# A change to a kernel

A Trainium2 kernel in raw Bass. Each change is traced through the code before it is run; then its result is given, and at the end why.

## The inputs

From the reference program:

~~~python
D_MODEL = 1024
BATCH = 1
SEQ = 512
DEPTH = 1
HEAD_DIM = 64
N_ATTN_HEADS = 8
ATTN_WIDTH = N_ATTN_HEADS * HEAD_DIM
N_RWKV_HEADS = 8
RWKV_WIDTH = N_RWKV_HEADS * HEAD_DIM
MIX_WIDTH = ATTN_WIDTH + RWKV_WIDTH
RWKV_DECAY_LORA = 32
RWKV_AAA_LORA = 32
RWKV_GATE_LORA = 96
RWKV_SHIFT_WIDTH = 3 * RWKV_WIDTH + RWKV_DECAY_LORA + RWKV_AAA_LORA + RWKV_GATE_LORA
IN_PROJ_WIDTH = 3 * ATTN_WIDTH + RWKV_SHIFT_WIDTH
RWKV_DECAY_SCALE = math.exp(-0.5)
RWKV_GN_EPS = HEAD_DIM * 1e-5
MOBA_BLOCK = 256
MOBA_TOPK = 3
MOBA_QCHUNK = 32
N_EXPERTS = 32
TOP_K = 4
D_EXPERT = D_MODEL
SWIGLU_LIMIT = 7.0
SWIGLU_ALPHA = 1.702
MOE_BLOCK = 256
NORM_EPS = 1e-6
NEG_INF = -1e30
kernel_name = "hymba_moba_rwkv7_gptoss_moe_block"
_drawn_inputs = setup_inputs
def setup_inputs(seed: int = 0) -> dict:
    key = jax.random.key(seed)
    ks = jax.random.split(key, 32)
    L, D, E, F = DEPTH, D_MODEL, N_EXPERTS, D_EXPERT
    nrm = lambda k, shape, s: jax.random.normal(k, shape, jnp.float32) * s
    return {
        "x": nrm(ks[0], (BATCH, SEQ, D), 1.0),
        "norm_mix_g": 1.0 + nrm(ks[1], (L, D), 0.05),
        "w_in": nrm(ks[2], (L, D, IN_PROJ_WIDTH), D ** -0.5),
        "attn_norm_g": 1.0 + nrm(ks[3], (L, ATTN_WIDTH), 0.05),
        "rwkv_mu": jax.random.uniform(ks[4], (L, RWKV_SHIFT_WIDTH), jnp.float32),
        "rwkv_w0": nrm(ks[5], (L, RWKV_WIDTH), 0.5),
        "rwkv_w2": nrm(ks[6], (L, RWKV_DECAY_LORA, RWKV_WIDTH), 0.1),
        "rwkv_a0": nrm(ks[7], (L, RWKV_WIDTH), 0.1),
        "rwkv_a2": nrm(ks[8], (L, RWKV_AAA_LORA, RWKV_WIDTH), 0.1),
        "rwkv_g2": nrm(ks[9], (L, RWKV_GATE_LORA, RWKV_WIDTH), RWKV_GATE_LORA ** -0.5),
        "rwkv_k_k": 0.85 + nrm(ks[10], (L, RWKV_WIDTH), 0.05),
        "rwkv_k_a": 1.0 + nrm(ks[11], (L, RWKV_WIDTH), 0.05),
        "rwkv_r_k": nrm(ks[12], (L, N_RWKV_HEADS, HEAD_DIM), 0.1),
        "rwkv_ln_g": 1.0 + nrm(ks[13], (L, RWKV_WIDTH), 0.05),
        "rwkv_ln_b": nrm(ks[14], (L, RWKV_WIDTH), 0.01),
        "w_out": nrm(ks[15], (L, MIX_WIDTH, D), MIX_WIDTH ** -0.5),
        "norm_ffn_g": 1.0 + nrm(ks[16], (L, D), 0.05),
        "w_router": nrm(ks[17], (L, D, E), D ** -0.5),
        "b_router": nrm(ks[18], (L, E), 0.01),
        "moe_w_gate": nrm(ks[19], (L, E, D, F), D ** -0.5),
        "moe_b_gate": nrm(ks[20], (L, E, F), 0.01),
        "moe_w_up": nrm(ks[21], (L, E, D, F), D ** -0.5),
        "moe_b_up": nrm(ks[22], (L, E, F), 0.01),
        "moe_w_down": nrm(ks[23], (L, E, F, D), F ** -0.5),
        "moe_b_down": nrm(ks[24], (L, E, D), 0.01),
        "norm_final_g": 1.0 + nrm(ks[25], (D,), 0.05),
    }
def setup_inputs(seed=0):
    import zlib
    import numpy as np
    out = dict(_drawn_inputs(seed))
    spreads = {}
    factors = {'rwkv_k_k': 15.085,
     'rwkv_ln_b': 5.495,
     'b_router': 2.725,
     'moe_b_gate': 8.0,
     'moe_b_up': 22.06,
     'moe_b_down': 8.0}
    for name, (base, spread) in spreads.items():
        noise = np.random.default_rng([zlib.crc32(name.encode()), seed]).standard_normal(out[name].shape)
        drawn = base * np.exp(spread * noise) if base else spread * noise
        out[name] = __import__('jax').numpy.asarray(drawn.astype(out[name].dtype))
    for name, factor in factors.items():
        out[name] = (out[name] * factor).astype(out[name].dtype)
    return out
~~~

## The kernel

This version passes the check below. Parts that the changes do not touch are left out, as marked.

~~~python
import math
from contextlib import ExitStack
import concourse.bass as bass
from concourse import mybir
def hymba_block(nc, t_in, out):
    F32, F32R, BF16 = mybir.dt.float32, mybir.dt.float32r, mybir.dt.bfloat16
    I32, U32 = mybir.dt.int32, mybir.dt.uint32
    ALU = mybir.AluOpType
    ACT = mybir.ActivationFunctionType
    AXX = mybir.AxisListType.X
    ds = bass.ds
    P = 128
    D, SEQ, HD = 1024, 512, 64
    TT = SEQ // P
    KT = D // P
    HP = 4
    CH = 64
    NE, TOPK = 32, 4
    NB = SEQ * TOPK // P + NE
# ... lines 20 to 26 left out
    EPS, GN_EPS = 1e-6, HD * 1e-5
    LIMIT, ALPHA = 7.0, 1.702
    SKIP = 1.0e6
    NBT = NB + 2
# ... lines 31 to 33 left out
    w_in_v = t_in["w_in"][0].rearrange("(p k) n -> p k n", k=KT)
    w_out_v = t_in["w_out"][0].rearrange("(c p) n -> p c n", p=P)
    wg_v = t_in["moe_w_gate"].rearrange("l e (p k) f -> (l e) p (k f)", k=KT)
    wu_v = t_in["moe_w_up"].rearrange("l e (p k) f -> (l e) p (k f)", k=KT)
    wd_v = t_in["moe_w_down"].rearrange("l e (p k) f -> (l e) p (k f)", k=KT)
# ... lines 39 to 43 left out
    with ctx:
        pair = [ctx.enter_context(nc.psum_tensor(f"banks{2 * i}_{2 * i + 1}", [P, 1024], F32)) for i in range(4)]
        bank = [pair[i // 2][:, (i % 2) * 512:(i % 2) * 512 + 512] for i in range(8)]
        H = sb("residual", [P, TT, D])
        biasb = sb("expert_bias_parts", [96, 3, D], BF16)
        ident = sb("ident", [P, P])
        ss = sb("sum_squares", [P, 3 * TT])
        rms = sb("rms_scale", [P, 3 * TT])
# ... lines 52 to 55 left out
        w_rout = sb("w_router", [P, KT, NE])
        triu = sb("tri_strict", [P, P], BF16)
        ones_b = sb("ones_b", [P, P], BF16)
        iotaB = sb("iota_blocks", [P, NBT])
        iotaR = sb("iota_rows", [P, P])
        pair_ids = sb("pair_ids", [P, 3, TT * TOPK])
        lane32 = sb("lane_mod_32", [P, 1])
        blk_exp = sb("block_expert", [P, NBT], I32)
        n_blk = sb("n_blocks", [P, 2], I32)
        expsel = sb("expert_selector", [96, NBT], BF16)
        idx_x = sb("slot_token", [P, NBT], I32)
        idx_y = sb("slot_pair", [P, NBT], I32)
        gates = sb("gates", [P, TT, TOPK])
# ... lines 69 to 75 left out
        g_mix = sb("norm_mix_g", [P, KT], scope=pre)
# ... lines 77 to 94 left out
        xs = sb("x_scaled", [P, 2, D], scope=pre)
# ... lines 96 to 101 left out
        xnh = sb("xn_hi", [P, KT, 512], F32R, scope=a_scope)
        xnl = sb("xn_lo", [P, KT, 512], F32R, scope=a_scope)
        XR = sb("x_unshifted", [P, 2, 513], scope=a_scope)
        DF = sb("x_shift_diff", [P, 2, 512], scope=a_scope)
        bias_raw = sb("expert_bias_words", [96, D], scope=a_scope)
# ... lines 107 to 152 left out
        AsT, Xi, XiT, Pm = (H[:, k, :].rearrange("p (j h t) -> p j h t", j=2, h=HP) for k in range(4))
# ... lines 154 to 164 left out
        g_ffn = sb("norm_ffn_g", [P, D])
# ... lines 166 to 169 left out
        XN2 = sb("xn2", [P, TT, D], scope=rt)
        X2T = sb("xn2_T", [P, KT, 512], scope=rt)
# ... lines 172 to 175 left out
        OH = sb("onehot", [P, TT, TOPK, NE], scope=rt)
# ... lines 177 to 182 left out
        bend = sb("block_end", [P, NE], scope=rt)
        bst = sb("slot_start", [P, NE], scope=rt)
        rank = sb("slot_of_expert", [P, TT, NE], scope=rt)
        dtmp = sb("dest_parts", [P, TT, TOPK, NE], scope=rt)
        dest = sb("dest", [P, TT * TOPK], scope=rt)
        destb = sb("dest_block", [P, TT * TOPK], scope=rt)
        destr = sb("dest_row", [P, TT * TOPK], scope=rt)
        dcmp = sb("dest_cmp", [P, TT * TOPK, NBT], scope=rt)
        iotaBx = sb("iota_128_blocks", [P, NBT], scope=rt)
        ohR = sb("onehot_row", [P, TT * TOPK, P], BF16, scope=rt)
        rhsv = sb("pair_value", [P, 3, TT * TOPK, NBT], BF16, scope=rt)
        ecmp = sb("expert_cmp", [P, NBT, NE], scope=rt)
        bef = sb("block_expert_f", [P, NBT], scope=rt)
        slotv = sb("slot_value", [P, 2, NBT], scope=rt)
        skipv = sb("slot_skip", [P, NBT], scope=rt)
        rt.close()
        mo = ctx.enter_context(ExitStack())
        XB = sb("x_block", [P, 2, D], scope=mo)
        xbh = [sb(f"x_block_T_hi{q}", [P, KT, P], F32R, scope=mo) for q in range(2)]
        xbl = [sb(f"x_block_T_lo{q}", [P, KT, P], F32R, scope=mo) for q in range(2)]
# ... lines 203 to 205 left out
        GT = sb("gate_act", [P, D], scope=mo)
        SG = sb("gate_sigmoid", [P, D], scope=mo)
        UP = sb("up_act", [P, D], scope=mo)
        HB = sb("h_block", [P, D], scope=mo)
        hbh = sb("h_block_T_hi", [P, KT, P], F32R, scope=mo)
        hbl = sb("h_block_T_lo", [P, KT, P], F32R, scope=mo)
        YB = sb("y_block", [P, D], scope=mo)
        YG = raw2[:, 0:2 * TOPK, :].rearrange("p (a k) d -> p a k d", a=2)
        g_fin = sb("norm_final_g", [P, D], scope=mo)
        FO = XB
        xn2_d = nc.dram_tensor("xn2_rows", (SEQ, D), F32, kind="Internal").ap()
        y_d = nc.dram_tensor("y_pair_rows", (SEQ * TOPK, D), F32, kind="Internal").ap()
        sems = {}
        def S(name):
            if name not in sems:
                sems[name] = ctx.enter_context(nc.semaphore(name))
            return sems[name]
# ... lines 223 to 225 left out
            def link(self, ins):
                self.n += 1
                ins.then_inc(self.sem, 1)
                self.eng.wait_ge(self.sem, self.base + self.n)
        hi_done, lo_done, w_used = S("hi_done"), S("lo_done"), S("weights_used")
        class Ring:
# ... lines 232 to 236 left out
            def load(self, sp, n, k, src, view=None):
                if not isinstance(n, int) or n >= self.start + self.nraw:
                    sp.wait_ge(lo_done, n - (self.nraw - 1))
                dst = self.raw[:, k % self.nraw, :]
                sp.dma_start(dst if view is None else view(dst), src).then_inc(self.landed[k % self.nraw], 16)
# ... lines 242 to 267 left out
        def bc(ap, shape, axis):
            return ap.unsqueeze(axis).to_broadcast(shape)
        eye4 = bc(ident[:, :], [P, HP, P], 1)
# ... lines 271 to 276 left out
        def _(sp):
            for tt in range(TT):
                sp.dma_start(H[:, tt, :], x_d[tt * P:(tt + 1) * P, :]).then_inc(S("x_in"), 16)
            for n in range(IN_CH):
                if n < 24:
                    g, q = n // 4, n % 4
                    ring.load(sp, n, n, w_in_v[:, 2 * q:2 * q + 2, 512 * g:512 * g + 512],
                               lambda r: r.rearrange("p (k n) -> p k n", k=2))
                else:
                    q = n - 24
                    ring.load(sp, n, n, w_in_v[:, 4 * q:4 * q + 4, 3072:3232],
                               lambda r: r[:, 0:640].rearrange("p (k n) -> p k n", k=4))
            for c in range(OUT_CH):
                ring.load(sp, IN_CH + c, IN_CH + c, w_out_v[:, c, :])
            sp.wait_ge(S("state_written"), 2 * TT + 1)
            sp.wait_ge(S("rwkv_out"), TT + 1)
            for tt in range(TT):
                sp.dma_start(H[:, tt, :], x_d[tt * P:(tt + 1) * P, :]).then_inc(S("x_in"), 16)
            sp.wait_ge(S("mix_added"), 8)
            sp.dma_start(g_ffn[:, :], t_in["norm_ffn_g"][0].partition_broadcast(P)).then_inc(S("g_ffn_in"), 16)
            for c in range(12):
                xring.load(sp, MOE0 + c, c, (wg_v if c < 8 else wu_v)[0, :, (c % 8) * C:(c % 8 + 1) * C])
            for tt in range(TT):
                sp.wait_ge(S("xn2_ok"), tt + 1)
                sp.dma_start(xn2_d[tt * P:(tt + 1) * P, :], XN2[:, tt, :]).then_inc(S("xn2_stored"), 16)
            def chunk_src(w, e, c):
                return w[ds(e, 1), :, c * C:(c + 1) * C].rearrange("o p n -> (o p) n")
            for c in range(12, 16):
                xring.load(sp, MOE0 + c, c, wu_v[0, :, (c % 8) * C:(c % 8 + 1) * C])
            sp.wait_ge(S("tables_ok"), 1)
            nb = sp.value_load(n_blk[0:1, 0:1], min_val=NE, max_val=NB - 1)
            last_blk = sp.value_load(n_blk[0:1, 1:2], min_val=NE - 1, max_val=NB - 2)
            def block_loads(i, final=False):
                first = isinstance(i, int) and i == 0
                e = sp.value_load(blk_exp[0:1, ds(i, 1)], min_val=0, max_val=NE - 1)
                base = MOE0 + 8 + i * PER
                work = [] if first else [(wu_v, e)]
                if not final:
                    work.append((wg_v, sp.value_load(blk_exp[0:1, ds(i + 1, 1)], min_val=0, max_val=NE - 1)))
                work.append((wd_v, e))
                for k, (w, ex) in enumerate(work, 1 if first else 0):
                    for c in range(8):
                        xring.load(sp, base + (8 * k + c), 8 + 8 * k + c, chunk_src(w, ex, c))
            block_loads(0)
            block_loads(1)
            with sp.Fori(0, (NB - 2) // 2) as it:
                for q in range(2):
                    i = it * 2 + (2 + q)
                    with sp.If(i < last_blk):
                        block_loads(i)
                    with sp.If(i == last_blk):
                        block_loads(i, final=True)
            sp.dma_start(g_fin[:, :], t_in["norm_final_g"].partition_broadcast(P)).then_inc(S("g_fin_in"), 16)
            sp.wait_ge(S("y_stored"), nb * 16)
# ... lines 331 to 339 stand in the diff
                if tt < TT - 2:
                    sp.wait_ge(S("out_stored"), 16 * (tt + 1))
                    sp.sem_inc(S("final_free"), 1)
            sp.wait_ge(S("out_stored"), 16 * TT)
            sp.wait_ge(S("xn2_stored"), 16 * TT)
        @block.gpsimd
        def _(pool):
            ch = Chain(pool, "pool_chain")
            pool.memset(par_rows[:, :], 0.0).then_inc(S("param_rows_zero"), 1)
            pool.memset(XR[:, :, 0:1], 0.0).then_inc(S("zero_columns"), 1)
# ... lines 350 to 361 left out
            keep(mask_iu, mask_iu[:, :], [[1, P]], 0, -1, ALU.is_ge)
            pool.wait_ge(S("ms_ok"), 1)
            pool.tensor_tensor(rms[:, 0:4], ss[:, 0:4], neghalf[:, :].to_broadcast([P, 4]), ALU.pow)\
                .then_inc(S("rms_ok"), 1)
            ch.link(pool.memset(lvl[:, :, :], 1.0))
            for l in range(6):
                b = 1 << l
                v = lvl[:, l, :].rearrange("p (q h r) -> p q h r", h=2, r=b)
                keep(lvl, v, [[-2 * b, P // (2 * b)], [-1000, 2], [0, b]], -b, 1, ALU.is_ge)
                keep(lvl, v, [[2 * b, P // (2 * b)], [0, 2], [0, b]], 2 * b - 1, -1, ALU.is_ge)
            ch.link(pool.memset(lvl0T[:, :], 1.0))
            keep(lvl0T, lvl0T[:, :].rearrange("p (q h) -> p q h", h=2), [[-2, 64], [-1000, 2]], 1000, 1, ALU.is_equal)
            ch.link(pool.iota(dist[:, :], [[1, 512]], base=-384, channel_multiplier=-1,
                              allow_small_or_imprecise_dtypes=True))
            keep(dist, dist[:, :], [[-1, 512]], 384, 1, ALU.is_ge, -1.0e30)
# ... lines 377 to 380 left out
            keep(sel_T, sel_T[:, :], [[1, 512]], 0, -HD, ALU.is_ge)
            keep(sel_T, sel_T[:, :], [[-1, 512]], HD - 1, HD, ALU.is_ge)
            pool.memset(ones_b[:, :], 1.0)
            pool.iota(iota32[:, :], [[1, NE]], base=0, channel_multiplier=0, allow_small_or_imprecise_dtypes=True)
            pool.iota(iotaB[:, :], [[1, NBT]], base=0, channel_multiplier=0, allow_small_or_imprecise_dtypes=True)
# ... lines 386 to 391 left out
            for q in range(4):
                ch.link(pool.iota(lane32[32 * q:32 * q + 32, :], [[0, 1]], base=0, channel_multiplier=1,
# ... lines 394 to 396 left out
            pool.sem_inc(S("consts_ok"), 1)
# ... lines 398 to 411 left out
            for i in range(14):
                rows = (64, 96)[i - 12] if i >= 12 else P
# ... lines 414 to 416 left out
                pool.tensor_tensor(DF[0:rows, i % 2, :], XR[0:rows, i % 2, 0:512], XR[0:rows, i % 2, 1:513],
# ... lines 418 to 424 left out
            for h in range(HP):
                pool.wait_ge(S("sig_ok"), HP + h + 1)
                pool.wait_ge(S("kk_sq"), h + 1)
                ch.link(pool.tensor_scalar(T1[:, h % 2, :], AV[:, h, :], par[:, KA_ + h:KA_ + h + 1],
                                           one_m_ka[:, h:h + 1], ALU.mult, ALU.add))
                ch.link(pool.tensor_tensor(KX[:, h, :], KX[:, h, :], T1[:, h % 2, :], ALU.mult))
            pool.sem_inc(S("keys_ok"), 1)
# ... lines 432 to 439 left out
            def stage_bonus(tt):
                lc.base, lc.n = tt * 1, 0
                lc.link(pool.tensor_tensor(BP[:, :, :], tiles(RX[:, :, :], tt), tiles(KX[:, :, :], tt), ALU.mult))
                pool.tensor_tensor(BP[:, :, :], BP[:, :, :], bc(RKP, [P, HP, P], 2), ALU.mult)\
# ... lines 444 to 447 left out
            def add_identity(tt):
                pool.wait_ge(S("map_masked"), tt + 1)
                for c in range(2):
                    ins = pool.tensor_tensor(MTm[:, c], MTm[:, c], eye4, ALU.add)
# ... lines 452 to 459 left out
                stage_bonus(tt + 1)
                add_identity(tt)
                pool.wait_ge(S("r2_ok"), tt + 1)
                stage_r(tt + 1)
            add_identity(TT - 1)
            for h in range(HP):
                pool.wait_ge(S("gn_sq"), h + 1)
                pool.wait_ge(S("gate_out"), h + 1)
                pool.tensor_tensor(RX[:, h, :], RX[:, h, :], GG[:, h, :], ALU.mult).then_inc(S("gn_scaled"), 1)
# ... lines 469 to 481 stand in the diff
                ic.link(pool.tensor_copy(now_x[q][:, :], idx_x[:, ds(j, 1)]))
                pool.sem_inc(S("index_ready"), 1)
                pool.indirect_dma_start(
                    out=XB[:, q, :], out_offset=None, in_=xn2_d,
                    in_offset=bass.IndirectOffsetOnAxis(ap=now_x[q][:, :].bitcast(U32), axis=0),
                    bounds_check=last_x, oob_is_err=False).then_inc(S(f"xb_in{q}"), 16)
            def scatter(j, links):
                if not (isinstance(j, int) and j == 0):
                    pool.wait_ge(S("y_stored"), j * 16)
                ic.base, ic.n = links, 0
                ic.link(pool.tensor_copy(now_y[:, :], idx_y[:, ds(j, 1)]))
                pool.sem_inc(S("index_ready"), 1)
                pool.indirect_dma_start(
                    out=y_d, out_offset=bass.IndirectOffsetOnAxis(ap=now_y[:, :].bitcast(U32), axis=0),
                    in_=YB[:, :], in_offset=None,
                    bounds_check=last_y, oob_is_err=False).then_inc(S("y_stored"), 16)
            def select(j):
# ... lines 499 to 505 stand in the diff
            def block_pool(i, q, prev):
                glu(i)
                pool.wait_ge(S("up_down_bias"), i + 1)
                pool.wait_ge(S("xT_ps"), i + 1)
                select(i + 1)
                gather(i + 2, q, 2 if prev is None else i * 2 + 1)
                if prev is not None:
                    pool.wait_ge(S("y_act"), i)
                    scatter(prev, i * 2 + 2)
            block_pool(0, 0, None)
            block_pool(1, 1, 0)
            with pool.Fori(0, (NB - 2) // 2) as it:
                for q in range(2):
                    i = it * 2 + (2 + q)
                    with pool.If(i < last_blk):
                        block_pool(i, q, it * 2 + (1 + q))
                    with pool.If(i == last_blk):
                        glu(i)
                        pool.wait_ge(S("y_act"), i)
                        scatter(it * 2 + (1 + q), i * 2 + 1)
            pool.wait_ge(S("y_act"), nb)
            scatter(last_blk, nb * 2)
            pool.wait_ge(S("y_stored"), nb * 16)
# ... lines 529 to 537 stand in the diff
                ins = act.activation(xbh[q][:, 4 * b:4 * b + 4, :].rearrange("p k t -> p (k t)"), bank[6 + b], ACT.Copy)
            ins.then_inc(S("xT_hi"), 1)
        def y_act(act, i, prev, short=0):
            act.wait_ge(w_used, i * PER + (MOE0 + 8 - short))
            if not (isinstance(prev, int) and prev == 0):
                act.wait_ge(S("y_stored"), prev * 16)
            act.activation(YB[:, :], pair[2][:, :], ACT.Copy).then_inc(S("y_act"), 1)
        def block_act(act, i, q, prev, final=False):
            base = MOE0 + 8 + i * PER
            def hi(k):
# ... lines 548 to 558 left out
            if not final:
                xT_hi(act, i + 1, 1 - q)
# ... lines 561 to 569 left out
        def _(act):
            act.dma_start(g_mix[:, :], t_in["norm_mix_g"][0].rearrange("(p k) -> p k", k=KT)).then_inc(S("params_in"), 16)
            act.wait_ge(S("x_in"), 64)
            for tt in range(TT):
                ins = act.activation(pair[tt][:, :], H[:, tt, :], ACT.Square, accum_out=ss[:, tt:tt + 1])
            ins.then_inc(S("squares_ok"), 1)
# ... lines 576 to 578 left out
            act.dma_start(w_rout[:, :, :], t_in["w_router"][0].rearrange("(p k) e -> p k e", k=KT))\
# ... lines 580 to 595 left out
            for k in range(KT):
                act.activation(xnh[:, k, :], bank[k], ACT.Copy, scale=g_mix[:, k:k + 1]).then_inc(S("xnh_ok"), 1)
            for g in range(7):
# ... lines 599 to 609 left out
                elif g >= 3:
                    for c in range(4 if g < 6 else 2):
                        i = 4 * (g - 3) + c
                        rows = P if g < 6 else (64, 96)[c]
                        if i >= 2:
                            act.wait_ge(S("shifted_ok"), i - 1)
                        act.activation(XR[0:rows, i % 2, 1:513], bank[b0 + c][0:rows, :], ACT.Copy)\
                            .then_inc(S("unshifted_ok"), 1)
            for u in range(17):
                if u < 16:
# ... lines 620 to 623 left out
                    for j in range(2):
                        ins = act.activation(PR[:, z, j, 0:nk], SC[:, z, j, 0:nk], ACT.Exp,
                                             bias=nmax[:, 2 * u + j:2 * u + j + 1],
                                             accum_out=rsum[:, 2 * u + j:2 * u + j + 1])
# ... lines 628 to 663 left out
            act.sem_inc(S("rwkv_out"), 1)
# ... lines 665 to 706 left out
                    .then_inc(S("gate_out"), 1)
            for h in range(2):
                gate(h)
            norm_root(1)
            gate(2)
            norm_rows(1, 5)
            gate(3)
            for c in range(4):
                act.activation(mxh[:, c, :], MA[:, c, :], ACT.Copy).then_inc(S("mix_hi_ok"), 1)
            for h in range(HP):
# ... lines 717 to 724 stand in the diff
                xring.make_hi(act, MOE0 + c, c, c // NRAW2)
            act.wait_ge(S("x2T_ps"), TT)
            for k in range(0, KT, 2):
                act.activation(X2T[:, k, :], bank[k], ACT.Copy).then_inc(S("x2T_act"), 1)
            for c in range(4, 8):
                xring.make_hi(act, MOE0 + c, c, c // NRAW2)
            act.wait_ge(S("top_ok"), 1)
            for tt in range(TT):
# ... lines 733 to 742 stand in the diff
                for q in range(2):
                    i = it * 2 + (2 + q)
                    with act.If(i < last_blk):
                        block_act(act, i, q, it * 2 + (1 + q))
                    with act.If(i == last_blk):
                        block_act(act, i, q, it * 2 + (1 + q), final=True)
            y_act(act, nb, last_blk, 8)
# ... lines 750 to 756 stand in the diff
                ins = dve.tensor_tensor(xbl[q][:, 4 * b:4 * b + 4, :].rearrange("p k t -> p (k t)"), bank[6 + b],
                                        xbh[q][:, 4 * b:4 * b + 4, :].rearrange("p k t -> p (k t)").bitcast(F32),
                                        ALU.subtract)
            ins.then_inc(S("xT_ok"), 1)
        def gate_part(dve, j):
            if isinstance(j, int) and j == 0:
                dve.wait_ge(w_used, MOE0 + 8)
            else:
                dve.wait_ge(w_used, j * PER + MOE0)
                dve.wait_ge(S("h_ok"), j)
            dve.tensor_scalar(GT[:, :], pair[0][:, :], LIMIT, None, ALU.min).then_inc(S("gate_ok"), 1)
        def block_dve(dve, i, q, final=False):
# ... lines 769 to 781 left out
            dve.scalar_tensor_tensor(HB[:, :], UP[:, :], 1.0, GT[:, :], ALU.add, ALU.mult).then_inc(S("h_ok"), 1)
# ... lines 783 to 800 left out
        def _(dve):
            ch = Chain(dve, "dve_chain")
            dve.wait_ge(S("squares_ok"), 1)
            dve.tensor_scalar(ss[:, 0:4], ss[:, 0:4], 1.0 / D, EPS, ALU.mult, ALU.add).then_inc(S("ms_ok"), 1)
            dve.wait_ge(S("rms_ok"), 1)
            for tt in range(TT):
                if tt >= 2:
                    dve.wait_ge(S("xT_first"), tt - 1)
                dve.tensor_scalar(xs[:, tt % 2, :], H[:, tt, :], rms[:, tt:tt + 1], None, ALU.mult).then_inc(S("xs_ok"), 1)
            lo_range(dve, 0, 4)
            for k in range(KT):
# ... lines 812 to 817 left out
            dve.tensor_scalar(one_m_ka[:, :], par[:, KA_:KA_ + 4], -1.0, 1.0, ALU.mult, ALU.add).then_inc(S("params_ok"), 1)
            dsts = [RX, KX, VX]
            for g in range(7):
# ... lines 821 to 827 left out
                elif g >= 3:
                    for c in range(4 if g < 6 else 2):
                        i = 4 * (g - 3) + c
                        rows = P if g < 6 else (64, 96)[c]
                        dst = dsts[g - 3][:, c, :] if g < 6 else XL[0:rows, c, :]
                        dve.wait_ge(S("diff_ok"), i + 1)
                        dve.scalar_tensor_tensor(dst, DF[0:rows, i % 2, :], par[0:rows, MU + i:MU + i + 1],
                                                 XR[0:rows, i % 2, 1:513], ALU.mult, ALU.add)\
                            .then_inc(S("shifted_ok"), 1)
            def finish_queries(qt):
# ... lines 838 to 842 left out
                ch.link(dve.tensor_tensor(ON[:, :, :], b, bc(rinv[:, 8 * qt:8 * qt + 8], [P, 8, HD], 2), ALU.mult))
                ch.link(dve.tensor_tensor(OSQ[:, :, :], ON[:, :, :], ON[:, :, :], ALU.mult))
                ch.link(dve.reduce_sum(hss[:, qt, :], OSQ[:, :, :], AXX))
                dve.tensor_scalar(hss[:, qt, :], hss[:, qt, :], 1.0 / HD, EPS, ALU.mult, ALU.add).then_inc(S("att_ms"), 1)
                dve.wait_ge(S("att_rms"), qt + 1)
                dve.tensor_tensor(ON[:, :, :], ON[:, :, :], bc(hrs[:, qt, :], [P, 8, HD], 2), ALU.mult)\
                    .then_inc(S("att_on"), 1)
            def gain(qt):
                dve.wait_ge(S("attT_ps"), qt + 1)
                return dve.tensor_tensor(MA[:, :, qt * P:(qt + 1) * P], bank[4].rearrange("p (c t) -> p c t", t=P),
                                         bc(par[:, ATG:ATG + 4], [P, 4, P], 2), ALU.mult)
            for u in range(16):
# ... lines 855 to 858 left out
                for j in range(2):
                    ins = dve.scalar_tensor_tensor(SC[:, z, j, 0:nk], dist[:, 512 - nk:512], 2.0 ** -(2 * (u % 4) + j + 1),
                                                   bank[2 * z + j][:, 0:nk], ALU.mult, ALU.add)
                ch.link(ins)
                dve.reduce_max(nmax[:, 2 * u:2 * u + 2], SC[:, z, :, 0:nk], AXX, negate=True).then_inc(S("scores_ok"), 1)
# ... lines 864 to 870 left out
            dve.sem_inc(S("att_done"), 1)
            def inverse_root(y, x, tmp):
# ... lines 873 to 875 left out
                ch.link(dve.scalar_tensor_tensor(y, tmp, 1.5, y, ALU.add, ALU.mult))
            def scan(h):
                dve.wait_ge(S("sig_ok"), h + 1)
                dve.tensor_tensor_scan(CS[:, h, :, :].rearrange("p c t -> p (c t)"), SCM[:, :],
                                       SIG[:, h, :, :].rearrange("p c t -> p (c t)"), 0.0, ALU.mult, ALU.add)
# ... lines 881 to 888 left out
            dve.sem_inc(S("norm_inv"), 1)
# ... lines 890 to 898 left out
            dve.sem_inc(S("prep_done"), 1)
            def m4(m):
                return bc(m, [P, HP, P], 1)
# ... lines 902 to 911 left out
            def tile_dve(tt, stage_next):
# ... lines 913 to 924 left out
                for j in range(2):
                    dve.tensor_tensor(XiT[:, j], XiT[:, j], eye4, ALU.add)
                    dve.tensor_tensor(Xi[:, j], Xi[:, j], eye4, ALU.add).then_inc(S("inv_ok"), 1)
# ... lines 928 to 942 left out
                for l in range(1, 6):
# ... lines 944 to 946 left out
                    for j in range(2):
                        dve.wait_ge(S("inv_ps"), tt * 10 + (2 * (l - 1) + j + 1))
                        if l < 5:
                            dve.tensor_tensor(Xi[:, j], Xi[:, j], bk(2 + j), ALU.add)
                        dve.tensor_tensor(XiT[:, j], XiT[:, j], bk(4 + j), ALU.add).then_inc(S("inv_ok"), 1)
# ... lines 952 to 958 left out
                dve.tensor_tensor(R2[:, :, :], bk(0), RSt[:, :, :], ALU.add).then_inc(S("r2_ok"), 1)
# ... lines 960 to 963 left out
                for c in range(2):
                    dve.wait_ge(S("chain_ps"), tt * 2 + (c + 1))
                    lc.link(dve.tensor_tensor(SN[:, :, :], bk(6 + c), NN[:, c], ALU.add))
# ... lines 967 to 975 left out
            for h in range(HP):
                dve.wait_ge(S("gn_mean"), h + 1)
                dve.scalar_tensor_tensor(RX[:, h, :], bank[4 + h], -1.0 / HD, RX[:, h, :], ALU.mult, ALU.add)\
                    .then_inc(S("gn_centered"), 1)
            def gated_bonus(h):
                dve.wait_ge(S("gate_out"), h + 1)
                dve.scalar_tensor_tensor(VX[:, h, :], VX[:, h, :], par[:, LNB + h:LNB + h + 1], G[:, h, :],
                                         ALU.add, ALU.mult).then_inc(S("bonus_gated"), 1)
# ... lines 984 to 988 left out
            dve.tensor_scalar(NV[:, :], bank[4][:, 0:8 * TT], 1.0 / HD, GN_EPS, ALU.mult, ALU.add)\
# ... lines 990 to 993 left out
            dve.sem_inc(S("norm_inv"), 1)
            gated_bonus(2)
            gated_bonus(3)
            for h in range(HP):
# ... lines 998 to 1001 left out
                dve.tensor_tensor(RX[:, h, :], RX[:, h, :], VX[:, h, :], ALU.add).then_inc(S("gn_normed"), 1)
# ... lines 1003 to 1009 left out
            for tt in range(TT):
                for f in range(2):
                    hs = H[:, tt, 512 * f:512 * f + 512]
                    dve.tensor_tensor(hs, hs, bank[2 * tt + f], ALU.add).then_inc(S("mix_added"), 1)
            dve.wait_ge(S("squares_ok"), 2)
            dve.tensor_scalar(ss[:, 4:8], ss[:, 4:8], 1.0 / D, EPS, ALU.mult, ALU.add).then_inc(S("ms_ok"), 1)
            dve.wait_ge(S("g_ffn_in"), 16)
            dve.wait_ge(S("rms_ok"), 2)
            for tt in range(TT):
                dve.scalar_tensor_tensor(XN2[:, tt, :], H[:, tt, :], rms[:, 4 + tt:5 + tt], g_ffn[:, :],
# ... lines 1020 to 1022 left out
            dve.wait_ge(S("x2T_ps"), TT)
            for k in range(1, KT, 2):
                dve.tensor_copy(X2T[:, k, :], bank[k]).then_inc(S("x2T_dve"), 1)
# ... lines 1026 to 1028 left out
            ch.link(dve.tensor_tensor(LG[:, :, :], bank[0][:, 0:128].rearrange("p (t e) -> p t e", e=NE),
                                      bc(b_rout[:, :], [P, TT, NE], 1), ALU.add))
# ... lines 1031 to 1037 left out
            dve.sem_inc(S("top_ok"), 1)
            ch.link(dve.tensor_copy(idx8f[:, :, :], idx8[:, :, :]))
            ch.link(dve.tensor_tensor(OH[:, :, :, :], idx8f[:, :, 0:4].unsqueeze(3).to_broadcast([P, TT, TOPK, NE]),
                                      iota32[:, :].unsqueeze(1).unsqueeze(1).to_broadcast([P, TT, TOPK, NE]), ALU.is_equal))
            with nc.allow_low_precision("memberships are 0 or 1"):
                dve.reduce_sum(MB[:, :, :], OH[:, :, :, :].rearrange("p t k e -> p t e k"), AXX).then_inc(S("member_ok"), 1)
            dve.wait_ge(S("gate_exp"), 1)
            ch.link(dve.reciprocal(rgs[:, :], gsum[:, :]))
            ch.link(dve.tensor_tensor(gates[:, :, :], gates[:, :, :], bc(rgs[:, :], [P, TT, TOPK], 2), ALU.mult))
            dve.wait_ge(S("rank_ps"), 1)
            cnt = bank[2][:, 0:NE]
            for b in range(4):
                ins = dve.tensor_scalar(nbv[:, b, :], cnt, float(P * b) if b else -1.0, None, ALU.is_gt)
            ch.link(ins)
            ch.link(dve.reduce_sum(nbl[:, :], nbv[:, :, :].rearrange("p b e -> p e b"), AXX))
            ch.link(dve.tensor_tensor_scan(bend[:, :], onesf[:, :], nbl[:, :], 0.0, ALU.mult, ALU.add))
            ch.link(dve.tensor_tensor(bst[:, :], bend[:, :], nbl[:, :], ALU.subtract))
            ch.link(dve.tensor_scalar(bst[:, :], bst[:, :], float(P), None, ALU.mult))
            ch.link(dve.tensor_tensor(rank[:, :, :], bank[1][:, 0:128].rearrange("p (t e) -> p t e", e=NE),
                                      bc(bst[:, :], [P, TT, NE], 1), ALU.add))
# ... lines 1058 to 1069 stand in the diff
                                      ALU.is_equal))
# ... lines 1071 to 1084 stand in the diff
            sp_ = bank[3][:, 0:2 * NBT].rearrange("p (a b) -> p a b", a=2)
            ch.link(dve.tensor_copy(slotv[:, :, :], sp_))
            ch.link(dve.tensor_scalar(skipv[:, :], slotv[:, 1, :], 0.0, SKIP, ALU.is_equal, ALU.mult))
# ... lines 1088 to 1094 stand in the diff
            gate_part(dve, 0)
            block_dve(dve, 0, 0)
            block_dve(dve, 1, 1)
            with dve.Fori(0, (NB - 2) // 2) as it:
                for q in range(2):
                    i = it * 2 + (2 + q)
                    with dve.If(i < last_blk):
                        block_dve(dve, i, q)
# ... lines 1103 to 1125 stand in the diff
            on = ON[:, :, :].rearrange("p h d -> p (h d)")
            for c in range(4):
                last = pe.matmul(bank[4][:, c * P:(c + 1) * P], on[:, c * P:(c + 1) * P], ident[:, :],
                                 start=True, stop=True, is_transpose=True)
            last.then_inc(S("attT_ps"), 1)
        @block.tensor
        def _(pe):
            def flip(o, i, n=P):
                return pe.matmul(o, i, ident[0:n, 0:n], start=True, stop=True, is_transpose=True)
            pe.wait_ge(S("ident_ok"), 1)
            pe.wait_ge(S("squares_ok"), 1)
            for tt in range(TT):
                pe.wait_ge(S("xs_ok"), tt + 1)
                for k in range(KT):
                    last = flip(bank[k][:, tt * P:(tt + 1) * P], xs[:, tt % 2, k::KT])
                last.then_inc(S("xT_first"), 1)
            pe.wait_ge(S("xnl_ok"), KT)
            pe.wait_ge(S("params_in"), 16 * NPAR)
            flip(bank[7][:, 0:48], par_rows[:, :], 48).then_inc(S("param_ps"), 1)
            for g in range(6):
# ... lines 1146 to 1154 left out
                for q in range(4):
# ... lines 1156 to 1159 left out
                    for c in range(4):
                        for j in range(2):
                            k = 2 * q + j
                            start, stop = k == 0, k == KT - 1
# ... lines 1164 to 1172 left out
            for q in range(2):
# ... lines 1174 to 1177 left out
                for o, cs in ((bank[0], slice(0, P)), (bank[1][0:96, :], slice(64, 160))):
                    for j in range(4):
                        k = 4 * q + j
                        last = three(pe, o, wh[:, j, cs], wl[:, j, cs], xnh[:, k, :], xnl[:, k, :], k == 0, k == KT - 1,
# ... lines 1182 to 1253 left out
            def tile_pe(tt):
# ... lines 1255 to 1332 left out
                for h in range(8):
                    j = h % 2
                    o = bank[5][64 * j:64 * j + 64, (h // 2) * P:(h // 2 + 1) * P]
                    pe.matmul(o, UZ[:, 1, h, :], RBm[:, j, h // 2, :], start=h < 2, stop=False, skip_group_check=True)
                    pe.matmul(o, Vt[:, h * CH:(h + 1) * CH], RKm[:, j, h // 2, :], start=False, stop=False,
                              skip_group_check=True)
                pe.wait_ge(S("r2_ok"), tt + 1)
                for c in range(2):
                    if c == 1:
                        pe.wait_ge(S("state_written"), tt * 2 + 2)
                    for h in range(HP):
                        last = pe.matmul(bank[5][:, h * P + 64 * c:h * P + 64 * c + 64], ST[:, h, :],
                                         R2[:, h, 64 * c:64 * c + 64], start=False, stop=c == 1, skip_group_check=True)
# ... lines 1346 to 1373 left out
                for tt in range(TT):
                    for f in range(2):
                        ts, fs = slice(tt * P, (tt + 1) * P), slice(512 * f, 512 * f + 512)
                        last = three(pe, bank[2 * tt + f], whi[:, n % NHL, fs], wlo[:, n % NHL, fs], mxh[:, c, ts],
                                     mxl[:, c, ts], c == 0, c == OUT_CH - 1, True)
                last.then_inc(w_used, 1)
            pe.wait_ge(S("mix_added"), 8)
            for tt in range(TT):
                pe.wait_ge(S("xn2_ok"), tt + 1)
# ... lines 1383 to 1394 stand in the diff
                for t2 in range(tt + 1):
                    pe.matmul(bank[1][:, tt * NE:(tt + 1) * NE], (triu if t2 == tt else ones_b)[:, :], MB[:, t2, :],
                              start=t2 == 0, stop=t2 == tt)
            for tt in range(TT):
                last = pe.matmul(bank[2][:, 0:NE], ones_b[:, :], MB[:, tt, :], start=tt == 0, stop=tt == TT - 1)
            last.then_inc(S("rank_ps"), 1)
            pe.wait_ge(S("pairs_ok"), 1)
            NP = TT * TOPK
            for half, parts in ((0, (0, 1)), (1, (2,))):
                seq = [(v, m) for v in parts for m in range(NP)]
                for z, (v, m) in enumerate(seq):
# ... lines 1406 to 1413 stand in the diff
                pe.wait_ge(lo_done, n + 1)
                for f in range(2):
                    fs = slice(512 * f, 512 * f + 512)
                    last = three(pe, o[:, fs], whi2[:, k % NHL2, fs], wlo2[:, k % NHL2, fs], xh[:, kt, :], xl[:, kt, :],
                                 False, kt == KT - 1, True)
                last.then_inc(w_used, 1)
            def block_transpose(src, done):
                for k in range(KT):
                    last = flip(bank[6 + k // 4][:, (k % 4) * P:(k % 4 + 1) * P], src[:, k::KT])
                last.then_inc(done, 1)
            pe.wait_ge(S("xb_in0"), 16)
            block_transpose(XB[:, 0, :], S("xT_ps"))
            pe.wait_ge(S("bias_sel"), 1)
            for f in range(2):
                last = bias(bank[f], 0, f)
            for c in range(8):
# ... lines 1430 to 1435 stand in the diff
                base, k0 = MOE0 + 8 + i * PER, 8
                if prev is not None:
                    pe.wait_ge(S("up_ok"), i)
                for f in range(2):
                    bias(bank[2 + f], 1, f)
                for c in range(8):
                    chunk(base + c, k0 + c, pair[1], xbh[q], xbl[q], c)
                    if c == 2:
                        if prev is not None:
# ... lines 1445 to 1474 left out
            with pe.Fori(0, (NB - 2) // 2) as it:
                for q in range(2):
                    i = it * 2 + (2 + q)
                    with pe.If(i < last_blk):
                        block_pe(i, q, it * 2 + (1 + q))
                    with pe.If(i == last_blk):
# ... lines 1481 to 1499 left out
~~~

## The check

Each version is built for the chip and then run in the instruction-level simulator with its race detector on. The run must end, and the outputs must be finite and agree with the reference within bounds. A version can fail by a data race, a semaphore race, a deadlock, NaN or inf, wrong values, a read of memory that it has not written, or a refusal by the build. The simulator fills memory that was never written with NaN and refuses most reads of bytes that still belong to an earlier tile.

## Change 1, to the kernel above

~~~diff
--- before.py
+++ after.py
@@ -331,9 +331,10 @@
             for tt in range(TT):
                 if tt >= 2:
                     sp.wait_ge(S("combined"), tt - 1)
-                sp.dma_start(YG[:, tt % 2, :, :],
-                             y_d[tt * P * TOPK:(tt + 1) * P * TOPK, :].rearrange("(p k) d -> p k d", k=TOPK))\
-                    .then_inc(S(f"y_pairs_in{tt % 2}"), 16)
+                rows = y_d[tt * P * TOPK:(tt + 1) * P * TOPK, :].rearrange("(p k) d -> p k d", k=TOPK)
+                for f in range(2):
+                    sp.dma_start(YG[:, tt % 2, 2 * f:2 * f + 2, :], rows[:, 2 * f:2 * f + 2, :])\
+                        .then_inc(S(f"y_pairs_in{tt % 2}{f}"), 16)
             for tt in range(TT):
                 sp.wait_ge(S("final_ok"), tt + 1)
                 sp.dma_start(out[0, tt * P:(tt + 1) * P, :], FO[:, tt % 2, :]).then_inc(S("out_stored"), 16)
@@ -469,13 +470,11 @@
             pool.wait_ge(S("ms_ok"), 2)
             pool.tensor_tensor(rms[:, 4:8], ss[:, 4:8], neghalf[:, :].to_broadcast([P, 4]), ALU.pow)\
                 .then_inc(S("rms_ok"), 1)
-            pool.wait_ge(S("tables_ok"), 1)
-            nb = pool.value_load(n_blk[0:1, 0:1], min_val=NE, max_val=NB - 1)
-            last_blk = pool.value_load(n_blk[0:1, 1:2], min_val=NE - 1, max_val=NB - 2)
+            last_x, last_y = pool.to_reg(SEQ - 1), pool.to_reg(SEQ * TOPK - 1)
             pool.wait_ge(S("xn2_stored"), 16 * TT)
             pool.memset(XB[:, :, :], 0.0).then_inc(S("xb_zero"), 1)
             pool.wait_ge(S("xb_zero"), 1)
-            last_x, last_y = pool.to_reg(SEQ - 1), pool.to_reg(SEQ * TOPK - 1)
+            pool.wait_ge(S("slots_ok"), 1)
             ic = Chain(pool, "index_chain")
             def gather(j, q, links):
                 ic.base, ic.n = links, 0
@@ -499,7 +498,10 @@
                 pool.tensor_copy(bsel[:, :], expsel[:, ds(j, 1)].to_broadcast([96, P])).then_inc(S("bias_sel"), 1)
             gather(0, 0, 0)
             gather(1, 1, 1)
+            pool.wait_ge(S("tables_ok"), 1)
             select(0)
+            nb = pool.value_load(n_blk[0:1, 0:1], min_val=NE, max_val=NB - 1)
+            last_blk = pool.value_load(n_blk[0:1, 1:2], min_val=NE - 1, max_val=NB - 2)
             def glu(i):
                 pool.wait_ge(S("sigmoid_ok"), i + 1)
                 pool.tensor_tensor(GT[:, :], GT[:, :], SG[:, :], ALU.mult).then_inc(S("glu_ok"), 1)
@@ -529,9 +531,9 @@
             pool.wait_ge(S("xb_in0"), (nb + 2) // 2 * 16)
             pool.wait_ge(S("xb_in1"), (nb + 1) // 2 * 16)
             for tt in range(TT):
-                pool.wait_ge(S("ms_final"), tt + 1)
+                pool.wait_ge(S("ms_ok"), tt + 3)
                 pool.tensor_tensor(rms[:, 8 + tt:9 + tt], ss[:, 8 + tt:9 + tt], neghalf[:, :], ALU.pow)\
-                    .then_inc(S("rms_final"), 1)
+                    .then_inc(S("rms_ok"), 1)
         def xT_hi(act, j, q):
             act.wait_ge(S("xT_ps"), j + 1)
             for b in range(2):
@@ -717,8 +719,8 @@
                 act.wait_ge(S("gn_normed"), h + 1)
                 act.activation(mxh[:, 4 + h, :], RX[:, h, :], ACT.Copy).then_inc(S("mix_hi_ok"), 1)
             hi_range(act, IN_CH + NHL, MOE0)
-            act.wait_ge(S("mix_added"), 8)
-            for tt in range(TT):
+            for tt in range(TT):
+                act.wait_ge(S("mix_added"), 2 * tt + 2)
                 ins = act.activation(pair[tt][:, :], H[:, tt, :], ACT.Square, accum_out=ss[:, 4 + tt:5 + tt])
             ins.then_inc(S("squares_ok"), 1)
             for c in range(4):
@@ -733,10 +735,10 @@
                 ins = act.activation(gates[:, tt, :], top8[:, tt, 0:4], ACT.Exp, bias=ntop[:, tt:tt + 1],
                                      accum_out=gsum[:, tt:tt + 1])
             ins.then_inc(S("gate_exp"), 1)
+            xT_hi(act, 0, 0)
             act.wait_ge(S("tables_ok"), 1)
             nb = act.value_load(n_blk[0:1, 0:1], min_val=NE, max_val=NB - 1)
             last_blk = act.value_load(n_blk[0:1, 1:2], min_val=NE - 1, max_val=NB - 2)
-            xT_hi(act, 0, 0)
             block_act(act, 0, 0, None)
             block_act(act, 1, 1, 0)
             with act.Fori(0, (NB - 2) // 2) as it:
@@ -750,7 +752,7 @@
             for tt in range(TT):
                 act.wait_ge(S("combined"), tt + 1)
                 act.activation(pair[tt][:, :], H[:, tt, :], ACT.Square,
-                               accum_out=ss[:, 8 + tt:9 + tt]).then_inc(S("squares_final"), 1)
+                               accum_out=ss[:, 8 + tt:9 + tt]).then_inc(S("squares_ok"), 1)
         def xT_lo(dve, j, q):
             dve.wait_ge(S("xT_hi"), j + 1)
             for b in range(2):
@@ -1058,12 +1060,10 @@
             ch.link(dve.tensor_tensor(dtmp[:, :, :, :], OH[:, :, :, :],
                                       rank[:, :, :].unsqueeze(2).to_broadcast([P, TT, TOPK, NE]), ALU.mult))
             ch.link(dve.reduce_sum(dest[:, :], dtmp[:, :, :, :].rearrange("p t k e -> p (t k) e"), AXX))
-            ch.link(dve.tensor_scalar(iotaBx[:, :], iotaB[:, :], float(P), None, ALU.mult))
             NP = TT * TOPK
-            ch.link(dve.tensor_tensor(dcmp[:, :, :], bc(dest[:, :], [P, NP, NBT], 2), bc(iotaBx[:, :], [P, NP, NBT], 1),
-                                      ALU.is_ge))
-            ch.link(dve.reduce_sum(destb[:, :], dcmp[:, :, :], AXX))
-            ch.link(dve.tensor_scalar(destb[:, :], destb[:, :], -1.0, None, ALU.add))
+            ch.link(dve.tensor_scalar(destb[:, :], dest[:, :], 1.0 / P, -(P - 1) / (2.0 * P), ALU.mult, ALU.add))
+            for shift in (1.5 * 2.0 ** 23, -1.5 * 2.0 ** 23):
+                ch.link(dve.tensor_scalar(destb[:, :], destb[:, :], shift, None, ALU.add))
             ch.link(dve.scalar_tensor_tensor(destr[:, :], destb[:, :], -float(P), dest[:, :], ALU.mult, ALU.add))
             dve.tensor_tensor(ohR[:, :, :], bc(destr[:, :], [P, NP, P], 2), bc(iotaR[:, :], [P, NP, P], 1), ALU.is_equal)
             ch.link(dve.tensor_tensor(dcmp[:, :, :], bc(destb[:, :], [P, NP, NBT], 2), bc(iotaB[:, :], [P, NP, NBT], 1),
@@ -1071,14 +1071,6 @@
             for v in range(3):
                 ins = dve.tensor_tensor(rhsv[:, v], dcmp[:, :, :], bc(pair_ids[:, v, :], [P, NP, NBT], 2), ALU.mult)
             ins.then_inc(S("pairs_ok"), 1)
-            ch.link(dve.tensor_tensor(ecmp[:, :, :], bc(iotaB[:, :], [P, NBT, NE], 2), bc(bend[:, :], [P, NBT, NE], 1),
-                                      ALU.is_ge))
-            ch.link(dve.reduce_sum(bef[:, :], ecmp[:, :, :], AXX))
-            ch.link(dve.tensor_scalar(bef[:, :], bef[:, :], float(NE - 1), None, ALU.min))
-            dve.tensor_copy(blk_exp[:, :], bef[:, :])
-            dve.tensor_scalar(expsel[:, :], bef[0:96, :], lane32[0:96, :], None, ALU.is_equal)
-            dve.tensor_copy(n_blk[:, 0:1], bend[:, NE - 1:NE])
-            dve.tensor_scalar(n_blk[:, 1:2], bend[:, NE - 1:NE], -1.0, None, ALU.add)
             for c in range(6, 8):
                 xring.make_lo(dve, MOE0 + c, c)
             dve.wait_ge(S("slots_ps"), 1)
@@ -1088,7 +1080,16 @@
             dve.scalar_tensor_tensor(idx_x[:, :], slotv[:, 0, :], 0.25, skipv[:, :], ALU.mult, ALU.add)
             ch.link(dve.tensor_tensor(slotv[:, 0, :], slotv[:, 0, :], slotv[:, 1, :], ALU.add))
             ch.link(dve.scalar_tensor_tensor(idx_y[:, :], slotv[:, 0, :], -1.0, skipv[:, :], ALU.add, ALU.add))
-            dve.sem_inc(S("tables_ok"), 1)
+            dve.sem_inc(S("slots_ok"), 1)
+            ch.link(dve.tensor_tensor(ecmp[:, :, :], bc(iotaB[:, :], [P, NBT, NE], 2), bc(bend[:, :], [P, NBT, NE], 1),
+                                      ALU.is_ge))
+            ch.link(dve.reduce_sum(bef[:, :], ecmp[:, :, :], AXX))
+            ch.link(dve.tensor_scalar(bef[:, :], bef[:, :], float(NE - 1), None, ALU.min))
+            dve.tensor_copy(blk_exp[:, :], bef[:, :])
+            dve.tensor_scalar(expsel[:, :], bef[0:96, :], lane32[0:96, :], None, ALU.is_equal)
+            dve.tensor_copy(n_blk[:, 0:1], bend[:, NE - 1:NE])
+            dve.tensor_scalar(n_blk[:, 1:2], bend[:, NE - 1:NE], -1.0, None, ALU.add)\
+                .then_inc(S("tables_ok"), 1)
             nb = dve.value_load(n_blk[0:1, 0:1], min_val=NE, max_val=NB - 1)
             last_blk = dve.value_load(n_blk[0:1, 1:2], min_val=NE - 1, max_val=NB - 2)
             xT_lo(dve, 0, 0)
@@ -1103,23 +1104,27 @@
                     with dve.If(i == last_blk):
                         block_dve(dve, i, q, final=True)
             dve.wait_ge(S("y_stored"), nb * 16)
-            for tt in range(TT):
-                dve.wait_ge(S(f"y_pairs_in{tt % 2}"), 16 * (tt // 2 + 1))
-                for k in range(TOPK):
-                    ins = dve.scalar_tensor_tensor(H[:, tt, :], YG[:, tt % 2, k, :], gates[:, tt, k:k + 1], H[:, tt, :],
-                                                   ALU.mult, ALU.add)
-                    if k < TOPK - 1:
-                        ch.link(ins)
-                ins.then_inc(S("combined"), 1)
-                dve.wait_ge(S("squares_final"), tt + 1)
-                dve.tensor_scalar(ss[:, 8 + tt:9 + tt], ss[:, 8 + tt:9 + tt], 1.0 / D, EPS, ALU.mult, ALU.add)\
-                    .then_inc(S("ms_final"), 1)
-                dve.wait_ge(S("rms_final"), tt + 1)
-                dve.wait_ge(S("g_fin_in"), 16)
-                if tt >= 2:
-                    dve.wait_ge(S("final_free"), tt - 1)
-                dve.scalar_tensor_tensor(FO[:, tt % 2, :], H[:, tt, :], rms[:, 8 + tt:9 + tt], g_fin[:, :],
-                                         ALU.mult, ALU.mult).then_inc(S("final_ok"), 1)
+            for tt in range(TT + 1):
+                if tt < TT:
+                    for k in range(TOPK):
+                        if k % 2 == 0:
+                            dve.wait_ge(S(f"y_pairs_in{tt % 2}{k // 2}"), 16 * (tt // 2 + 1))
+                        ins = dve.scalar_tensor_tensor(H[:, tt, :], YG[:, tt % 2, k, :], gates[:, tt, k:k + 1], H[:, tt, :],
+                                                       ALU.mult, ALU.add)
+                        if k < TOPK - 1:
+                            ch.link(ins)
+                    ins.then_inc(S("combined"), 1)
+                if tt >= 1:
+                    t = tt - 1
+                    dve.wait_ge(S("squares_ok"), t + 3)
+                    dve.tensor_scalar(ss[:, 8 + t:9 + t], ss[:, 8 + t:9 + t], 1.0 / D, EPS, ALU.mult, ALU.add)\
+                        .then_inc(S("ms_ok"), 1)
+                    dve.wait_ge(S("rms_ok"), t + 3)
+                    dve.wait_ge(S("g_fin_in"), 16)
+                    if t >= 2:
+                        dve.wait_ge(S("final_free"), t - 1)
+                    dve.scalar_tensor_tensor(FO[:, t % 2, :], H[:, t, :], rms[:, 8 + t:9 + t], g_fin[:, :],
+                                             ALU.mult, ALU.mult).then_inc(S("final_ok"), 1)
         def att_flip(pe, qt, pe_probs):
             pe.wait_ge(S("att_on"), qt + 1)
             pe.wait_ge(S("probsT_ok"), pe_probs)
@@ -1383,12 +1388,11 @@
                 for k in range(KT):
                     last = flip(bank[k][:, tt * P:(tt + 1) * P], XN2[:, tt, k::KT])
                 last.then_inc(S("x2T_ps"), 1)
-            pe.wait_ge(S("x2T_act"), KT // 2)
-            pe.wait_ge(S("x2T_dve"), KT // 2)
-            for tt in range(TT):
-                for k in range(KT):
+            for k in range(KT):
+                pe.wait_ge(S("x2T_dve" if k % 2 else "x2T_act"), k // 2 + 1)
+                for tt in range(TT):
                     last = pe.matmul(bank[0][:, tt * NE:(tt + 1) * NE], X2T[:, k, tt * P:(tt + 1) * P], w_rout[:, k, :],
-                                     start=k == 0, stop=k == KT - 1)
+                                     start=k == 0 and tt == 0, stop=k == KT - 1, skip_group_check=True)
             last.then_inc(S("logits_ps"), 1)
             pe.wait_ge(S("member_ok"), 1)
             for tt in range(TT):
@@ -1406,8 +1410,6 @@
                     last = pe.matmul(bank[3][:, half * NBT:(half + 1) * NBT], ohR[:, m, :], rhsv[:, v, m, :],
                                      start=z == 0, stop=z == len(seq) - 1)
             last.then_inc(S("slots_ps"), 1)
-            pe.wait_ge(S("tables_ok"), 1)
-            last_blk = pe.value_load(n_blk[0:1, 1:2], min_val=NE - 1, max_val=NB - 2)
             def bias(o, w, f, last_of=False):
                 return pe.matmul(o, bsel[:, :], biasb[:, w, 512 * f:512 * f + 512], start=True, stop=False)
             def chunk(n, k, o, xh, xl, kt):
@@ -1430,6 +1432,8 @@
                 if c == 0:
                     pe.wait_ge(S("xT_ok"), 1)
                 chunk(MOE0 + c, c, pair[0], xbh[0], xbl[0], c)
+            pe.wait_ge(S("tables_ok"), 1)
+            last_blk = pe.value_load(n_blk[0:1, 1:2], min_val=NE - 1, max_val=NB - 2)
             def xb_turn(j, q):
                 return (j // 2 + 1) if isinstance(j, int) else (j + (1 if q else 2)) // 2
             def block_pe(i, q, prev, final=False):
~~~

### Trace

1. Hunks in order.
 - SP final loads: two DMAs per tile into halves of `YG`, on new semaphores `y_pairs_in{tt%2}{f}`.
 - Pool: the `tables_ok` wait and `value_load`s go below the two gathers. `memset(XB)` now follows only `xn2_stored`, and a `slots_ok` wait comes after it.
 - Pool, ACT and DVE tail: `ms_final`, `rms_final`, `squares_final` become `ms_ok`, `rms_ok`, `squares_ok` at counts 3 to 6.
 - ACT: second squares wait per tile on `mix_added`; `xT_hi(act, 0, 0)` precedes the `tables_ok` wait.
 - DVE routing: `destb` by rounding; block tables computed after `slots_ok`; `tables_ok` attached to the last `n_blk` write.
 - DVE final loop skewed by one tile.
 - PE: logits loop k-outer in bank 0, one `start`; the `tables_ok` wait goes below the first gate chunks.

2. Split `YG` loads. For tt=0, f=0 fills k=0,1 and f=1 fills k=2,3. DVE waits 16 on `y_pairs_in00` at k=0 and on `y_pairs_in01` at k=2. For tt=2 SP first waits `combined >= 1`, so buffer 0 is spent, and DVE then waits for 32. For tt=3 it waits `combined >= 2`. Each semaphore has one DMA in flight, as the Trainium skill's DMA page demands for a count to mean landed data.

3. Merged counters. `squares_ok` reaches 1, then 2 after the mix, then 3..6. DVE at t=0 waits 3 and at t=3 waits 6. Pool waits `ms_ok` 3..6, and DVE waits `rms_ok` 3..6. Each has one incrementing engine in the printed lines, so no count can be met early.

4. Skewed loop, can it stick? tt=0 combines only. tt=1 raises `combined` to 2 and finishes t=0. SP's load of tile 3 needs `combined >= 2`, so SP then reaches `final_ok >= 1`, stores, and raises `final_free`. At tt=3 DVE waits `final_free >= 1` for t=2; at tt=4, t=3 waits for 2. Both are supplied without needing a later DVE instruction. No cycle.

5. Squares per tile. ACT writes `pair[tt]`, banks 2tt and 2tt+1, after `mix_added >= 2*tt+2`. DVE increments per bank in that order, so both banks of the tile have been read and `H[:, tt]` is final. DVE meanwhile reads other banks. Closed.

6. `destb`. dest = 128q + r gives q + r/128 - 127/256, whose offset runs from -0.496 at r=0 to +0.496 at r=127. Adding and subtracting 1.5·2^23 in separate stored fp32 operations rounds to q. All intermediates are multiples of 1/256, hence exact. The values are right.

7. Logits. k=0, tt=0 has `start`, which clears bank 0's bits over all four quadrants. tt=1..3 at k=0 find clear bits and overwrite; the Trainium skill's PSUM page gives this idiom for disjoint columns. Bank 0's transposed data is read by ACT for k=0, and `x2T_act >= 1` precedes the overwrite. The loop ends having waited both counters to 4, so all eight banks are free.

8. Early PE and ACT work. The transposes use banks 6 and 7, whose readers are waited for in step 7. `bias(bank[0])` waits `bias_sel`, which Pool raises after `tables_ok`. Bank 3, read by DVE as `sp_`, is next written in `block_pe`, after PE's own `tables_ok` wait. Closed.

9. Pool `memset(XB)`. What lay in those bytes before? `XB` is the first printed tile of scope `mo`, opened right after `rt.close()`; `rt` held `XN2`, `X2T`, `OH`, `dtmp` and so on. `XB` therefore takes bytes that `rt` tiles used, and by the allocation order `XN2` is the likely overlap (lines 166 to 169 are left out, so the address is not exact). The old order was `pool.wait_ge(S("tables_ok"), 1)`, `xn2_stored`, then the memset. `tables_ok` came after DVE's whole routing chain, hence after PE's reads of `XN2` and of `X2T`.
 Now the waits are `ms_ok >= 2` and `xn2_stored >= 64`. The latter covers DVE's writes of `XN2` and the stores. It does not cover `last = flip(bank[k][:, tt * P:(tt + 1) * P], XN2[:, tt, k::KT])`: PE reads after `xn2_ok >= tt+1`, and `x2T_ps` is not waited for by Pool. For tt=3 the store and the flips start from the same `xn2_ok`, with nothing between them. If the overlap is instead with a later `rt` tile, its routing reads and writes come later still, and are equally unordered. The memset is a race against `rt`.

10. DVE `n_blk`. Writers: `dve.tensor_copy(n_blk[:, 0:1], ...)` and `dve.tensor_scalar(n_blk[:, 1:2], ...).then_inc(S("tables_ok"), 1)`. Next printed line: `nb = dve.value_load(n_blk[0:1, 0:1], ...)`, then `last_blk`. Is there a wait between? None: neither write is a `ch.link`, and DVE never waits on `tables_ok`. Before the change both writes preceded the `slots_ps` wait and several links, which completed them. The VectorE page of the Trainium skill says that the drain does not make a same-engine read after write safe. The registers can be loaded while the writes are in flight. SP, ACT, PE and Pool do wait on `tables_ok`; only DVE does not.

11. Other consumers. `idx_x` precedes linked DVE operations and then `slots_ok`, so the gathers see it. `blk_exp` and `expsel` precede the incrementing instruction in DVE's FIFO. Pool's `select(0)` is after `tables_ok`. These hold.

12. Weighing. Arithmetic, semaphore counts and PSUM ordering close. Two accesses do not: the early `XB` memset over `rt` bytes, met first, with the exact overlap unseen; and DVE's `value_load` of `n_blk` directly after unwaited writes, which is present on every schedule. Both are unordered accesses to SBUF, so the race detector is expected to report a data race, before any wrong block count could show.

Verdict before the run: it fails with a data race (chance of passing: 9 in 100).

### Result

The version failed with a data race.

~~~text
RaceCondition: Single-core race (core 0)
WRITE(x_block) without proper synchronization with prior op READ(xn2) which is PE instruction #2118, but this WRITE is only synchronized with PE instructions through #2117.
Prior Instruction I-6192 :  PE Matmult wait:S[xn2_ok]>=1 out=[dt.float32@banks0_1_set:[[1024, 128], [1, 128]]] in=[dt.float32@ident_set:[[128, 128], [1, 128]], dt.float32@xn2_set:[[4096, 128], [8, 128]]] start_tensor_calc=True stop_tensor_calc=True is_transpose=True tile_size=(128, 128) tile_position=(0, 0) 
Current Instruction I-1385 :  PL Memset wait:S[xn2_stored]>=64 out=[dt.float32@x_block_set:[[2048, 128], [1, 2048]]] mode=Const constant=0  update:S[xb_zero]++1
~~~

## Trying a fix

Step 9: Pool I-1385, the `x_block` memset behind `xn2_stored` >= 64, is synchronized with PE only through #2117, while flip #2118 (I-6192) reads `xn2`. Pool needs `x2T_ps` at `TT`, which keeps the memset early. Step 10's `n_blk` loads need DVE's `tables_ok` wait too.

~~~diff
--- before.py
+++ after.py
@@ -473,4 +473,5 @@
             last_x, last_y = pool.to_reg(SEQ - 1), pool.to_reg(SEQ * TOPK - 1)
             pool.wait_ge(S("xn2_stored"), 16 * TT)
+            pool.wait_ge(S("x2T_ps"), TT)
             pool.memset(XB[:, :, :], 0.0).then_inc(S("xb_zero"), 1)
             pool.wait_ge(S("xb_zero"), 1)
@@ -1091,4 +1092,5 @@
             dve.tensor_scalar(n_blk[:, 1:2], bend[:, NE - 1:NE], -1.0, None, ALU.add)\
                 .then_inc(S("tables_ok"), 1)
+            dve.wait_ge(S("tables_ok"), 1)
             nb = dve.value_load(n_blk[0:1, 0:1], min_val=NE, max_val=NB - 1)
             last_blk = dve.value_load(n_blk[0:1, 1:2], min_val=NE - 1, max_val=NB - 2)
~~~

The fourth `x2T_ps` increment follows all flips, so the memset comes after every PE read of `XN2`; those flips need nothing later from Pool. DVE's new wait is supplied by its own preceding instruction and orders both `n_blk` writes before the loads. The risk left is that `XB` also overlaps a hidden `rt` tile with later users, or a fault elsewhere; the likely layout, with `XN2` first, speaks against the overlap. Chance of passing: 83 in 100.

The patched version passed the check.

The pass confirms that the patched version builds and agrees with the reference, with no race reported; it was not run on a chip. The `x2T_ps` wait cures the reported fault and gives up the memset's overlap with PE's flips. Putting `slots_ok` above the memset would also order them, but would undo more of the change. DVE's `tables_ok` wait was not tested alone, so its need is not proven. The forecast's layout, `XN2` first, is a guess at left-out lines.

## Why change 1 failed

The rule comes from the message: a write must be synchronised with another engine's prior read of its bytes. Before the change, `tables_ok`, raised after DVE's `slots_ps` wait, put the flips before the memset. A chip could be harmed too: nothing in the changed code holds the memset back until PE has read the rows, so its zeros could reach the flips in their place. Not run.

The trace in hindsight. The trace's forecast of a data race was right. Step 9 decided it: the printed waits leave PE's flips unordered, and the message confirms the likely overlap with `XN2`, which rested on left-out lines.

Step 6 is too broad in one sentence: "All intermediates are multiples of 1/256, hence exact" holds for the value before the shift, but after adding 1.5·2^23 the spacing is 1 and that stage rounds, as the step itself says just before. Its offsets, -127/256 at r=0 and 127/128 - 127/256 = 127/256 at r=127, hold, and the result q stands.

Step 10's second fault, DVE's loads of `n_blk`, is not in the message; the patched version adds `dve.wait_ge(S("tables_ok"), 1)` there. Whether the checker would report it alone is not run.

To carry over. When a wait is moved below a write into memory reused from a closed scope, list every engine that read or wrote the old tile and check that a remaining wait covers each one; a wait for the DMA that stored the tile does not cover PE's reads of it.
